# A change to a kernel

A Trainium2 kernel in Tile for eight cores. Each change is traced through the code before it is run; then its result is given, and at the end why.

## The inputs

From the reference program:

~~~python
D_MODEL = 1024
BATCH = 1
SEQ = 1024
DEPTH = 2
N_MIXERS = 2
D_TOK = 3 * D_MODEL // 4
D_MEM = D_MODEL - D_TOK
HG_EXPAND = 128
HG_HEADS = D_TOK // HG_EXPAND
HG_VDIM = D_TOK // HG_HEADS
HG_CHUNK = 64
GM_CHUNK = 128
GM_GROUPS = 6
GM_GDIM = D_TOK // GM_GROUPS
MEM_LEN = 256
MEM_HEADS = 4
MEM_HDIM = D_MEM // MEM_HEADS
D_FF = -(-8 * D_MODEL // (3 * 256)) * 256
N_A = (DEPTH + 1) // 2
N_B = DEPTH // 2
EPS = 1e-6
kernel_name = "hybrid_hgrn2_gmlp_memxattn"
_first_inputs = setup_float32
_narrow_inputs = setup_float32
~~~

The reference program's inputs, by name, type and shape, before any split over the cores:

~~~text
x: bfloat16 [1, 1024, 1024]
mem: bfloat16 [1, 256, 1024]
mix_norm: bfloat16 [2, 1024]
mem_norm: bfloat16 [2, 1024]
w_mem_kv: bfloat16 [2, 1024, 512]
w_out: bfloat16 [2, 1024, 1024]
hg_w_in: bfloat16 [1, 1024, 3328]
hg_lb: bfloat16 [3, 768]
hg_onorm: bfloat16 [1, 768]
gm_w_in: bfloat16 [1, 1024, 1792]
gm_ln_g: bfloat16 [1, 768]
gm_ln_b: bfloat16 [1, 768]
gm_ws: bfloat16 [1, 6, 128, 128]
gm_bs: bfloat16 [1, 6, 128]
ffn_norm: bfloat16 [2, 1024]
w_ffn_in: bfloat16 [2, 1024, 5632]
w_ffn_out: bfloat16 [2, 2816, 1024]
final_norm: bfloat16 [1024]
~~~

## The kernel

This version passes the check below. Parts that the changes do not touch are left out, as marked.

~~~python
import numpy as np
import concourse.bass as bass
import concourse.tile as tile
from concourse import mybir
from concourse.replica_groups import get_cc_xor_peer_info
from concourse.libnrt import logical_to_physical_core_id, PhysicalAddress, get_dma_mask_from_physical
BF = mybir.dt.bfloat16
F32 = mybir.dt.float32
H16 = mybir.dt.float16
U16 = mybir.dt.uint16
ACTF = mybir.ActivationFunctionType
ALU = mybir.AluOpType
AX = mybir.AxisListType
P = 128
D = 1024
KO = 8
NB = 2
T = 256
HPC = 3
DT = 384
FF = 2816
FH = 1408
NFT = 11
EPS = 1e-6
CHUNKS = [(0, 3), (3, 3), (6, 3), (9, 2)]
def input_shard_spec():
    return {
        "x": (None, ("core_a", "core_b"), None),
        "w_ffn_out": (None, "hbm", None),
    }
def _tables():
    tab = np.zeros((8, 20), np.float32)
    for r in range(8):
        j = r // 2
        for i in range(4):
            for m in range(4):
                tab[r, i * 4 + m] = 1.0 if i < m < j else 0.0
            tab[r, 16 + i] = 0.0 if i < j else -1.0e4
    cst = np.zeros((P, 128 + 32), np.float32)
    cst[:, 0:128] = np.eye(P)
    return tab, cst
def _peer(arm, rank):
    base = arm.logical - arm.logical % 8
    phys = logical_to_physical_core_id(base + rank, arm.node_id_4)
    pa = PhysicalAddress.from_phys(phys, node_id=arm.node_id_4)
    return dict(pid=pa.pnc, routing_id=pa.rid, dma_engine_mask=get_dma_mask_from_physical(arm.pa.phys, phys))
def kernel(tc, ins, outs):
    nc = tc.nc
    PSUM = bass.MemoryType.PSUM
    pools = [
        tc.tile_pool(name="cst", bufs=1),
        tc.tile_pool(name="wts", bufs=1),
        tc.tile_pool(name="act", bufs=1),
        tc.tile_pool(name="wrk", bufs=2),
        tc.tile_pool(name="ps", bufs=1, space=PSUM),
# ... lines 56 to 60 left out
def _body(tc, nc, ins, outs, cst, wts, act, wrk, ps):
    V, S, PE, G, SY = nc.vector, nc.scalar, nc.tensor, nc.gpsimd, nc.sync
    tab_np, _ = _tables()
    tab = nc.inline_tensor(tab_np, name="grp_tab")
    STW = 3 * 128 + 6
    st_s = act.tile([P, STW], BF, name="st_s")
    st_r = act.tile([P, 4, STW], BF, name="st_r")
    px = [act.tile([P, D], BF, name=f"px{b}") for b in range(NB)]
    rx = [[act.tile([P, D], BF, name=f"rx{e}{b}") for b in range(NB)] for e in range(2)]
    rx = rx + rx
    ls_s = [act.tile([P, 2], F32, name=f"ls_s{b}") for b in range(NB)]
    ls_r = [act.tile([P, 2], F32, name=f"ls_r{b}") for b in range(NB)]
    gat = [act.tile([P, 3, D], BF, name=f"gat{b}") for b in range(NB)]
    ones = cst.tile([P, 256], BF, name="ones")
    V.memset(ones[:], 1.0)
    ident32 = cst.tile([P, P], F32, name="ident32")
    V.memset(ident32[:], 0.0)
    tri = cst.tile([P, P], F32, name="tri")
    V.memset(tri[:], 1.0)
    rows = cst.tile([48, P], BF, name="rows")
    for n_, name in enumerate(("mix_norm", "ffn_norm", "mem_norm")):
        G.dma_start(out=rows[16 * n_:16 * n_ + 16, :], in_=ins[name][:, :].rearrange("l (k p) -> (l k) p", p=P))
    G.affine_select(out=ident32[:], in_=ident32[:], compare_op=ALU.not_equal, fill=1.0, base=0,
                    pattern=[[-1, P]], channel_multiplier=1)
    G.affine_select(out=tri[:], in_=tri[:], compare_op=ALU.is_ge, fill=0.0, base=0,
                    pattern=[[1, P]], channel_multiplier=-1)
    mhalf = cst.tile([P, 4], F32, name="mhalf")
# ... lines 88 to 90 left out
    ident = cst.tile([P, P], BF, name="ident")
    ident16 = cst.tile([P, P], H16, name="ident16")
# ... lines 93 to 98 left out
    with tc.collective(replica_groups=[list(range(8))], shared_outs=shared, sems=31) as cc:
        ET = mybir.EngineType
# ... lines 101 to 103 left out
def _main(tc, nc, ins, outs, cst, wts, act, wrk, ps, cc, tab, st_s, st_r, px, rx, ls_s, ls_r, gat, ident32, tri, ones, rows, ident, ident16, mhalf):
    V, S, PE, G, SY = nc.vector, nc.scalar, nc.tensor, nc.gpsimd, nc.sync
    POOL = mybir.EngineType.Pool
# ... lines 107 to 109 left out
    def bank(tag, dt=F32, name=None):
        n = 512 if dt == F32 else 1024
        return ps.tile([P, n], dt, tag=tag, bufs={"mm": 3, "acc": 3, "tr": 1, "wu": 1}[tag], name=name or tag)
    xb = [act.tile([P, D], BF, tag=f"xf{b}", name=f"xb{b}") for b in range(NB)]
    SY.dma_start(out=xb[0][:], in_=ins["x"][0, 0:P, :])
    S.dma_start(out=xb[1][:], in_=ins["x"][0, P:2 * P, :])
# ... lines 116 to 124 left out
    def wdma(out, in_):
        d = SY.dma_start(out=out, in_=in_)
        if held:
            tc.add_manual_dep(d.ins, held.pop().ins.name,
                              mybir.DependencyInfo(mybir.DependencyClass.Sync, mybir.DependencyReason.DATA), reason="states first")
        if len(dmas) >= 6:
            tc.add_manual_dep(d.ins, dmas[-6].ins.name,
                              mybir.DependencyInfo(mybir.DependencyClass.Sync, mybir.DependencyReason.DATA), reason="few in flight")
        dmas.append(d)
    def ko(ap):
        return ap.rearrange("(o p) n -> p o n", p=P)
    def slot(name):
        return wts.tile([P, KO * DT], BF, tag="wch", bufs=13, name=name)
    def cols_load(name, parts):
        t = slot(name)
        v = t[:].rearrange("p (o n) -> p o n", o=KO)
        for c, n, src in parts:
            m = 4 if n > P else 2
            for q in range(m):
                o = slice(q * KO // m, (q + 1) * KO // m)
                wdma(v[:, o, c:c + n], ko(src)[:, o, :])
        return v
    row4 = cst.tile([4, DT], BF, name="row4")
# ... lines 148 to 150 left out
    memb = [act.tile([P, D], BF, tag="xbn", bufs=2, name=f"memb{b}") for b in range(2)]
# ... lines 152 to 156 left out
    def load_wm(l):
        qsrc = [(0, P, w0[:, bass.ds(h128 + 3072, P)])] if l == 0 else []
        wm.append(cols_load(f"wm{l}", qsrc + [(P, P, ins["w_mem_kv"][l][:, bass.ds(h128, P)]),
                                       (2 * P, P, ins["w_mem_kv"][l][:, bass.ds(h128 + 256, P)])]))
    load_wm(0)
    wg = cols_load("wg", [(0, DT, w0[:, bass.ds(h384 + 2304, DT)])])
    tabt = cst.tile([P, 20], F32, name="tabt")
    SY.dma_start(out=tabt[:], in_=tab[bass.ds(pid, 1), :].broadcast_to([P, 20]))
    def rsqrt(out, in_, eps, scale=1.0):
        t = wrk.tile([P, 4], F32, tag="rsq", bufs=4, name="rsq")
        n = in_.shape[-1]
        V.tensor_scalar(t[:, 0:n], in_, scale, eps, ALU.mult, ALU.add)
        G.tensor_tensor(out, t[:, 0:n], mhalf[:, 0:n], ALU.pow)
    def n_sq(xt):
        ss = wrk.tile([P, 1], F32, tag="ss", bufs=3, name="ss")
        junk = wrk.tile([P, D], BF, tag="junk", bufs=1, name="junk")
        S.activation(junk[:], xt, ACTF.Square, accum_out=ss[:])
        return ss
    def n_rs(ss):
        r = wrk.tile([P, 1], F32, tag="rstd", bufs=4, name="rstd")
        rsqrt(r[:], ss[:], EPS, 1.0 / D)
        return r
    def n_xn(xt, r, out=None):
        xn = out if out is not None else wrk.tile([P, D], H16, tag="xn", bufs=2, name="xn")[:]
        V.tensor_scalar(xn, xt, r[:], None, ALU.mult)
        return xn
    def t_half(xn, half, tag="mm"):
        pt = bank(tag)
        for k in range(4):
            kk = half * 4 + k
            PE.matmul(pt[:, k * P:(k + 1) * P], lhsT=xn[:, kk * P:(kk + 1) * P], rhs=ident16[:], start=True, stop=True)
        return pt
    def t_evac(pt, half, g, out):
        V.tensor_tensor(out[:, half * 4:half * 4 + 4, :], pt[:].rearrange("p (k t) -> p k t", k=4),
                        g[:, half * 4:half * 4 + 4].unsqueeze(2).to_broadcast([P, 4, P]), ALU.mult)
    def norm_T(xn, g, out):
        for half in range(2):
            t_evac(t_half(xn, half), half, g, out)
    def hT_tile(b, name):
        return act.tile([P, KO, P], H16, tag=f"hT{b}", name=name)
    def mm_k(out, w, c0, n, rhs):
        for k in range(KO):
            PE.matmul(out, lhsT=w[:, k, c0:c0 + n], rhs=rhs[:, k, :], start=(k == 0), stop=(k == KO - 1))
    def send_pair(dst, src, sem, wait=2200):
        for arm in tc.SwitchCoreId([POOL], n=128):
            cc.remote_dma(dst, src, remote_sem=sem, **_peer(arm, (arm.logical % 8) ^ 1))
        cc.wait_inc(sem, 16, acquire=[dst], expected_ns=wait)
    wbank = bank("wu")
    def warm(n):
        for _ in range(n):
            PE.matmul(wbank[:, 0:256], lhsT=ones[:, 0:P], rhs=ones[:, 0:256], start=True, stop=True)
    warm(22)
    ss = [n_sq(xb[b][:]) for b in range(NB)]
    rA = n_rs(ss[0])
# ... lines 211 to 214 left out
    cols = cst.tile([P, 48], F32, name="cols")
# ... lines 216 to 228 left out
    c4 = cst.tile([P, 4, 3], F32, name="c4")
    V.tensor_copy(c4[:], r4[:, 0:12].rearrange("p (k d) -> p d k", d=4))
    hl = c4[:, 0:3, :]
    onrm = cst.tile([P, 3], F32, name="onrm")
    V.tensor_scalar(onrm[:], c4[:, 3, :], 0.5, None, ALU.mult)
    lbt = cst.tile([P, 6, 3], F32, name="lbt")
# ... lines 235 to 242 left out
    def proj_T(w, b):
        t = bank("acc")
        for i in range(HPC):
            mm_k(t[:, i * P:(i + 1) * P], w, i * P, P, hT[b])
        return t[:, 0:DT].rearrange("p (h t) -> p h t", h=HPC)
    mbig = cst.tile([P, 32], F32, name="mbig")
    mdia = cst.tile([P, 32], F32, name="mdia")
    s16 = cst.tile([P, 1], F32, name="s16")
    n16 = cst.tile([P, 1], F32, name="n16")
    mdu = cst.tile([P, 32], mybir.dt.int32, name="mdu")
# ... lines 253 to 260 left out
    scT = act.tile([P, NB, HPC, P], BF, name="scT")
    G.memset(scT[:].rearrange("p b h t -> p (b h t)").bitcast(F32), 0.0)
    kM = [act.tile([P, 2, 256], H16, name=f"kM{l}") for l in range(2)]
    for l in range(2):
        G.memset(kM[l][:].rearrange("p a b -> p (a b)").bitcast(F32), 0.0)
    def n_sq_v(xt):
        ss = wrk.tile([P, 1], F32, tag="ss", bufs=3, name="ssv")
        junk = wrk.tile([P, D], BF, tag="junk", bufs=1, name="junk")
        V.tensor_tensor_reduce(junk[:], xt, xt, 1.0, 0.0, ALU.mult, ALU.add, ss[:])
        return ss
    sg = act.tile([P, D], F32, tag="xr0", name="sg")[:, 0:768].rearrange("p (h t) -> p h t", h=HPC)
# ... lines 272 to 280 left out
    lb = cst.tile([P, 3, 3], F32, name="lb")
# ... lines 282 to 284 left out
    V.tensor_scalar(lb[:, 2, :], lbt[:, 5, :], -1.0, 1.0, ALU.mult, ALU.add)
    def mem_T_mm(k):
        pt = bank("mm")
        for u in range(2):
            for b in range(2):
                PE.matmul(pt[:, u * 256 + b * P:u * 256 + (b + 1) * P], lhsT=xm[b][:, (k + u) * P:(k + u + 1) * P], rhs=ident16[:], start=True, stop=True)
        return pt
    def mem_T_evac(l, mT, k, pt, dve=False):
        for u in range(2):
            if dve:
                V.tensor_scalar(mT[:, k + u, :], pt[:, u * 256:u * 256 + 256], gmem[l][:, k + u:k + u + 1], None, ALU.mult)
                continue
            S.activation(mT[:, k + u, :], pt[:, u * 256:u * 256 + 256], ACTF.Copy, scale=gmem[l][:, k + u:k + u + 1])
    mT0 = act.tile([P, KO, 256], H16, tag="m1", name="mT0")
    lf = [act.tile([P, DT], F32, tag=f"vg{i}", name=f"lf{i}")[:, 0:T] for i in range(2)]
    lf.append(wrk.tile([P, DT], F32, tag="sq", bufs=2, name="lf2")[:, 0:T])
    kT = act.tile([P, HPC, T], BF, tag="kT", name="kT")
    bb = act.tile([P, D], F32, tag="xr1", name="bb")[:, 0:768].rearrange("p (h t) -> p h t", h=HPC)
# ... lines 303 to 307 left out
    xmt = act.tile([P, 2, D], H16, tag="m0", name="xm")
    xm = [xmt[:, b, :] for b in range(2)]
    vt = act.tile([P, NB, DT], BF, name="vt")
    def tok_proj(out, w, hTb):
        for k in range(KO):
            PE.matmul(out, lhsT=hTb[:, k, :], rhs=w[:, k, :], start=(k == 0), stop=(k == KO - 1))
# ... lines 314 to 316 left out
    qT = act.tile([P, HPC, T], BF, name="qT")
    pqs = [proj_T(wq, b) for b in range(2)]
    ek = act.tile([P, HPC, T], BF, tag="x32", name="ek")
    kst = act.tile([P, HPC, T], BF, tag="x16", name="kst")
    def e_kst(i):
        V.tensor_tensor(kst[:, i, :], ek[:, i, :], kT[:, i, :], ALU.mult)
    kps = [bank("mm", BF), bank("tr", BF)]
    ktk = act.tile([P, HPC, NB, P], BF, tag="kb", name="ktk")
    def state_T(i):
        t, o = kps[i // 2], (i % 2) * 256
        for b in range(NB):
            PE.transpose(t[:, o + b * P:o + (b + 1) * P], kst[:, i, b * P:(b + 1) * P], ident[:])
    for i in range(HPC):
        for b in range(NB):
            c = slice(b * P, (b + 1) * P)
            V.tensor_tensor_scan(bb[:, i, c], ones[:, 0:P], lf[i][:, c], 0.0, ALU.mult, ALU.add)
        b2 = bb[:, i, :].rearrange("p (n t) -> p n t", t=P)
        V.tensor_tensor(lf[i].rearrange("p (n t) -> p n t", t=P), b2[:, :, P - 1:P].to_broadcast([P, 2, P]), b2, ALU.subtract)
        if i < 2:
            S.activation(vt[:, i, :], pvs[i][:, 0:DT], ACTF.Copy)
        S.activation(ek[:, i, :], lf[i], ACTF.Exp)
        if i:
            e_kst(i - 1)
            state_T(i - 1)
        if i == 1:
            S.activation(qT[:, :, 0:P], pqs[0], ACTF.Copy)
    dec = act.tile([P, HPC, NB], F32, name="dec")
    blast = bb[:].rearrange("p h (b t) -> p h b t", b=NB)[:, :, :, P - 1]
    ltot = act.tile([P, HPC], F32, name="ltot")
    V.tensor_scalar(xm[0], memb[0][:], rm[0][:], None, ALU.mult)
    e_kst(2)
    S.activation(dec[:], blast, ACTF.Exp)
    S.activation(qT[:, :, P:2 * P], pqs[1], ACTF.Copy)
    V.tensor_copy(ktk[:, 0:2].rearrange("p h b k -> p (h b k)"), kps[0][:, 0:512])
    state_T(2)
    def blk(t, b, u):
        return t[:, :, b * P:(b + 1) * P].rearrange("p h (n two u) -> p h n two u", two=2, u=u)
    def blk1(t, u):
        return t[:, :, :].rearrange("p h (n two u) -> p h n two u", two=2, u=u)
    def lvl_sub(hh, b):
        n = 64 // hh
        d = wrk.tile([P, HPC, P], F32, tag="dd", bufs=6, name=f"d{hh}")
        bv, dv = blk(bb, b, hh), blk1(d, hh)
        ref = bv[:, :, :, 0, hh - 1:hh].to_broadcast([P, HPC, n, hh])
        G.tensor_tensor(dv[:, :, :, 0, :], ref, bv[:, :, :, 0, :], ALU.subtract)
        G.tensor_tensor(dv[:, :, :, 1, :], bv[:, :, :, 1, :], ref, ALU.subtract)
        return d
    def mid_sub(b):
        d = wrk.tile([P, HPC, P], F32, tag="dd", bufs=6, name="db")
        b48 = bb[:, :, b * P:(b + 1) * P].rearrange("p h (n t) -> p h n t", t=16)
        G.tensor_tensor(d[:].rearrange("p h (n t) -> p h n t", t=16), b48, b48[:, :, :, 7:8].to_broadcast([P, HPC, 8, 16]), ALU.subtract)
        return d
    def lvl_exp(d, scale=1.0, e=None):
        e = wrk.tile([P, HPC, P], BF, tag="ee", bufs=4, name="e") if e is None else e
        S.activation(e[:], d, ACTF.Exp, scale=scale)
        return e
    xs = {hh: act.tile([P, HPC, T], BF, tag=f"x{hh}", name=f"x{hh}") for hh in (64, 32)}
    def lvl_mul(hh, b, e):
        ev, ov, kv, qv_ = blk1(e, hh), blk(xs[hh], b, hh), blk(kT, b, hh), blk(qT, b, hh)
        V.tensor_tensor(ov[:, :, :, 0, :], ev[:, :, :, 0, :], kv[:, :, :, 0, :], ALU.mult)
        V.tensor_tensor(ov[:, :, :, 1, :], ev[:, :, :, 1, :], qv_[:, :, :, 1, :], ALU.mult)
# ... lines 378 to 382 left out
    SA = act.tile([P, HPC, P], BF, name="SA")
    Sps = [bank("acc") for _ in range(3)]
    def state_mm(i, b):
        o = Sps[b][:, i * P:(i + 1) * P] if i < 2 else Sps[2][:, b * P:(b + 1) * P]
        PE.matmul(o, lhsT=ktk[:, i, b, :], rhs=vt[:, b, i * P:(i + 1) * P], start=True, stop=True)
        return o
    so = {(i, b): state_mm(i, b) for b in range(NB) for i in range(2)}
    for b in range(NB):
        so[2, b] = state_mm(2, b)
    pq = bank("tr")
    mm_k(pq[:, 0:P], wm[0], 0, P, hT[0])
    mm_k(pq[:, P:2 * P], wm[0], 0, P, hT[1])
    e64 = lvl_exp(d64[:])
    S.activation(SA[:, 0:2, :], Sps[0][:, 0:256].rearrange("p (h v) -> p h v", h=2), ACTF.Copy)
    S.activation(SA[:, 2, :], Sps[2][:, 0:P], ACTF.Copy)
    for i in range(HPC):
        st_last = V.scalar_tensor_tensor(st_s[:, i * P:(i + 1) * P], SA[:, i, :], dec[:, i, 1:2], so[i, 1], ALU.mult, ALU.add)
    V.tensor_scalar(xm[1], memb[1][:], rm[1][:], None, ALU.mult)
    d32 = lvl_sub(32, 0)
    db = mid_sub(0)
    d16 = lvl_sub(16, 0)
    for arm in tc.SwitchCoreId([POOL], n=128):
        r = arm.logical % 8
        for xr_ in (2, 4, 6):
            cc.remote_dma(st_r[:, r // 2, :], st_s[:], remote_sem=sem_st, **_peer(arm, r ^ xr_))
        tot = sum(bin(_peer(arm, r ^ xr_)["dma_engine_mask"]).count("1") for xr_ in (2, 4, 6))
        assert tot == 32, tot
    cc.wait_inc(sem_st, 32, acquire=[st_r[:]])
    eB = []
    for u in range(2):
        t = act.tile([P, D], BF, tag="xbn", bufs=2, name=f"eB{u}")
        eB += [t[:, v * DT:(v + 1) * DT].rearrange("p (h t) -> p h t", h=HPC) for v in range(2)]
    xs[16] = act.tile([P, HPC, T], BF, tag="x16", name="x16")
    qb = act.tile([P, HPC, T], BF, tag="vg0", name="qb")
    kb = act.tile([P, HPC, T], BF, tag="kb", name="kb")
    qst = act.tile([P, HPC, T], BF, tag="vg1", name="qst")
    qm0 = act.tile([P, T], H16, name="qm0")
    bs = [slice(b * P, (b + 1) * P) for b in range(NB)]
    vM = []
    def mem_k_mm(l, mT):
        pk = bank("mm")
        mm_k(pk[:, 0:256], wm[l], P, P, mT)
        return pk
    def mem_v_mm(l, mT, pk):
        for mt in range(2):
            for k in range(KO):
                PE.matmul(pk[:, 256 + mt * P:256 + (mt + 1) * P], lhsT=mT[:, k, mt * P:(mt + 1) * P], rhs=wm[l][:, k, 256:384],
                          start=(k == 0), stop=(k == KO - 1))
    def mem_kv_evac(l, pk):
        kk = kM[l]
        vv = act.tile([P, 2, P], H16, name=f"vM{l}")
        for hh in range(2):
            S.activation(kk[64 * hh:64 * hh + 64, hh, :], pk[64 * hh:64 * hh + 64, 0:256], ACTF.Copy)
        S.activation(vv[:], pk[:, 256:512].rearrange("p (a d) -> p a d", a=2), ACTF.Copy)
        vM.append(vv)
    ldt = act.tile([P, 4, HPC], F32, name="ldt")
    wl = act.tile([P, 2, 3, HPC], F32, name="wl")
    tmp = wrk.tile([P, 3, HPC, 4], F32, tag="wltmp", bufs=1, name="wltmp")
    def weights():
        V.tensor_tensor(ldt[:], st_r[:, :, 384:387], st_r[:, :, 387:390], ALU.add)
        V.tensor_tensor(tmp[:], ldt[:].rearrange("p m h -> p h m").unsqueeze(1).to_broadcast([P, 3, 3, 4]),
                        tabt[:, 0:12].rearrange("p (i m) -> p i m", i=3).unsqueeze(2).to_broadcast([P, 3, 3, 4]), ALU.mult)
        V.tensor_reduce(wl[:, 0], tmp[:], axis=AX.X, op=ALU.add)
        V.tensor_tensor(wl[:, 0], wl[:, 0], tabt[:, 16:19].unsqueeze(2).to_broadcast([P, 3, 3]), ALU.add)
        S.activation(wl[:, 0], wl[:, 0], ACTF.Exp)
        V.tensor_tensor(wl[:, 1], wl[:, 0], dec[:, :, 0].unsqueeze(1).to_broadcast([P, 3, 3]), ALU.mult)
    sw = act.tile([P, NB, 3, HPC, P], BF, name="sw")
    def weigh(b):
        for eng, s0, s1 in (((V, 0, 1), (G, 2, 3), (V, 1, 2)) if b == 0 else ((G, 0, 3),)):
            eng.tensor_tensor(sw[:, b, s0:s1], st_r[:, s0:s1, 0:DT].rearrange("p s (h v) -> p s h v", h=HPC),
                              wl[:, b, s0:s1].unsqueeze(3).to_broadcast([P, s1 - s0, HPC, P]), ALU.mult)
    def scores_mm(b):
        x64, x32, x16 = xs[64], xs[32], xs[16]
        pa = bank("acc")
        pbc = bank("acc" if b else "mm")
        t0 = b * P
        for i in range(HPC):
            c = i * P
            PE.matmul(pa[0:64, c + 64:c + 128], lhsT=x64[:, i, t0:t0 + 64], rhs=x64[:, i, t0 + 64:t0 + 128], start=True, stop=True)
        for i in range(HPC):
            c = i * P
            for u in range(2):
                o = 64 * u
                PE.matmul(pa[o:o + 32, c + o + 32:c + o + 64], lhsT=x32[:, i, t0 + o:t0 + o + 32],
                          rhs=x32[:, i, t0 + o + 32:t0 + o + 64], start=True, stop=True)
        for i in range(HPC):
            for u in range(4):
                o = 32 * u
                PE.matmul(pbc[o:o + 32, i * 32:i * 32 + 32], lhsT=x16[:, i, t0 + o:t0 + o + 32],
                          rhs=x16[:, i, t0 + o:t0 + o + 32], start=True, stop=True, tile_position=(0, o))
        for i in range(HPC):
            for u in range(4):
                o = 32 * u
                PE.matmul(pbc[o:o + 32, 128 + i * 32:128 + i * 32 + 32], lhsT=kb[:, i, t0 + o:t0 + o + 32],
                          rhs=qb[:, i, t0 + o:t0 + o + 32], start=True, stop=True, tile_position=(0, o))
        return pa, pbc
    def scores_evac(b, pa, pbc):
        pa3 = pa[:, 0:384].rearrange("p (h t) -> p h t", h=3)
        dd = wrk.tile([P, HPC, 32], F32, tag="dcomp", bufs=2, name="dcomp")
        V.tensor_tensor(dd[:], pbc[:, 0:96].rearrange("p (h t) -> p h t", h=3), mbig[:].unsqueeze(1).to_broadcast([P, 3, 32]), ALU.mult)
        V.copy_predicated(dd[:], mdu[:].unsqueeze(1).to_broadcast([P, 3, 32]), pbc[:, 128:224].rearrange("p (h t) -> p h t", h=3))
        for u in range(4):
            o = 32 * u
            if u % 2:
                S.activation(scT[o:o + 32, b, :, o:o + 32], dd[o:o + 32, :, :], ACTF.Copy)
            else:
                G.tensor_copy(scT[o:o + 32, b, :, o:o + 32], dd[o:o + 32, :, :])
        S.activation(scT[0:64, b, :, 64:128], pa3[0:64, :, 64:128], ACTF.Copy)
        V.tensor_copy(scT[0:32, b, :, 32:64], pa3[0:32, :, 32:64])
        V.tensor_copy(scT[64:96, b, :, 96:128], pa3[64:96, :, 96:128])
    def attn_mm(l, qmb, tag="acc"):
        pscore = bank(tag)
        PE.matmul(pscore[:], lhsT=qmb, rhs=kM[l][:].rearrange("p h m -> p (h m)"), start=True, stop=True)
        return pscore[:].rearrange("p (h m) -> p h m", h=2)
    def attn_max(s3):
        nm = wrk.tile([P, 4], F32, tag="nm", bufs=2, name="nm")
        V.tensor_reduce(nm[:, 0:2], s3, axis=AX.X, op=ALU.max)
        V.tensor_scalar(nm[:, 0:2], nm[:, 0:2], -0.125, None, ALU.mult)
        return nm
    def attn_exp(s3, nm):
        pr = wrk.tile([P, 2, 256], H16, tag="pr", bufs=2, name="pr")
        for hh in range(2):
            S.activation(pr[:, hh, :], s3[:, hh, :], ACTF.Exp, scale=0.125, bias=nm[:, hh:hh + 1], accum_out=nm[:, 2 + hh:3 + hh])
        return pr
    def attn_div(nm, pr):
        V.reciprocal(nm[:, 2:4], nm[:, 2:4])
        for hh in range(2):
            V.tensor_scalar(pr[:, hh, :], pr[:, hh, :], nm[:, 2 + hh:3 + hh], None, ALU.mult)
    def attn_T(pr):
        pT = bank("tr", H16)
        for hh in range(2):
            for mt in range(2):
                PE.transpose(pT[:, (hh * 2 + mt) * P:(hh * 2 + mt + 1) * P], pr[:, hh, mt * P:(mt + 1) * P], ident16[:])
        return pT
    def attn_Tc(pT):
        prT = wrk.tile([P, 4, P], H16, tag="prT", bufs=2, name="prT")
        V.tensor_copy(prT[:].rearrange("p a t -> p (a t)"), pT[:, 0:512])
        return prT
    def attn_o(l, prT, out):
        po = bank("mm")
        for hh in range(2):
            for mt in range(2):
                PE.matmul(po[64 * hh:64 * hh + 64, 0:P], lhsT=vM[l][:, mt, 64 * hh:64 * hh + 64], rhs=prT[:, hh * 2 + mt, :],
                          start=(mt == 0), stop=(mt == 1))
        S.activation(out, po[:, 0:P], ACTF.Copy)
    hd = [act.tile([P, 4, P], BF, tag=f"hd{b}", name=f"hd0{b}") for b in range(NB)]
    gts = [act.tile([P, DT], BF, tag=f"uT{b}", name=f"gate{b}") for b in range(NB)]
    def g_proj(b):
        pg = bank("acc")
        tok_proj(pg[:, 0:DT], wg, hT[b])
        return pg
    gth = {}
    def g_tanh(b, pg):
        gth[b] = wrk.tile([P, DT], F32, tag="sq", bufs=2, name="gth")
        S.activation(gth[b][:], pg[:, 0:DT], ACTF.Tanh, scale=0.5)
    def g_mul(b, pg):
        V.scalar_tensor_tensor(gts[b][:], gth[b][:], 1.0, pg[:, 0:DT], ALU.add, ALU.mult)
    def hg_mm(b):
        po = bank("acc")
        for i in range(HPC):
            o = po[:, i * P:(i + 1) * P]
            c = slice(i * P, (i + 1) * P)
            PE.matmul(o, lhsT=scT[:, b, i, :], rhs=vt[:, b, c], start=True, stop=False)
            if b:
                PE.matmul(o, lhsT=qst[:, i, P:2 * P], rhs=SA[:, i, :], start=False, stop=False)
            for s_ in range(3):
                PE.matmul(o, lhsT=qst[:, i, b * P:(b + 1) * P], rhs=sw[:, b, s_, i, :], start=False, stop=(s_ == 2))
        return po
    def hg_norm(b, po):
        sq = wrk.tile([P, DT], F32, tag="sq", bufs=2, name="sq")
        S.activation(sq[:], po[:, 0:DT], ACTF.Square)
        ss = wrk.tile([P, 3], F32, tag="ss3", bufs=2, name="ss3")
        V.tensor_reduce(ss[:], sq[:].rearrange("p (h v) -> p h v", h=3), axis=AX.X, op=ALU.add)
        r3 = wrk.tile([P, 3], F32, tag="r3", bufs=2, name="r3")
        rsqrt(r3[:], ss[:], EPS, 1.0 / P)
        return r3
    def hg_gate(b, po, r3):
        og = wrk.tile([P, DT], BF, tag="og", bufs=2, name="og")
        for i in range(HPC):
            c = slice(i * P, (i + 1) * P)
            V.scalar_tensor_tensor(og[:, c], po[:, c], r3[:, i:i + 1], gts[b][:, c], ALU.mult, ALU.mult)
        return og
    def hg_outT(b, og):
        pT = bank("tr", BF)
        for i in range(HPC):
            PE.transpose(pT[:, i * P:(i + 1) * P], og[:, i * P:(i + 1) * P], ident[:])
        V.tensor_tensor(hd[b][:, 0:3, :], pT[:, 0:384].rearrange("p (h t) -> p h t", h=3),
                        onrm[:].unsqueeze(2).to_broadcast([P, 3, P]), ALU.mult)
    held.append(st_last)
    load_wm(1)
    def load_wo(l):
        w = slot(f"wo{l}")
        v = w[:].rearrange("p (k n) -> p k n", k=3)
        m = wts.tile([P, D], BF, tag="wom", bufs=2, name=f"wom{l}")
        src = ins["w_out"][l, bass.ds(h384, DT), :].rearrange("(k p) n -> p k n", p=P)
        for k in range(3):
            wdma(v[:, k, :], src[:, k, :])
        wdma(m[:], ins["w_out"][l, bass.ds(h128 + 768, P), :])
        return lambda k, c: v[:, k, c] if k < 3 else m[:, c]
    def load_ffi(l):
        r = []
        for (c0, n) in CHUNKS:
            r.append([cols_load(f"ffi{l}{c0}{gu}", [(0, n * P, ins["w_ffn_in"][l][:, bass.ds(h1408 + (gu * FF + c0 * P), n * P)])])
                      for gu in range(2)])
        return r
    def load_ffo(l):
        r = []
        for (c0, n) in CHUNKS:
            v = slot(f"ffo{l}{c0}")[:].rearrange("p (k n) -> p k n", k=3)
            for k in range(n):
                wdma(v[:, k, :], ins["w_ffn_out"][l, (c0 + k) * P:(c0 + k + 1) * P, :])
            r.append(v)
        return r
    wo0 = load_wo(0)
    lng = cst.tile([P, 2, DT], BF, name="lng")
    SY.dma_start(out=lng[:, 0, :], in_=ins["gm_ln_g"][0:1, bass.ds(h384, DT)].broadcast_to([P, DT]))
    SY.dma_start(out=lng[:, 1, :], in_=ins["gm_ln_b"][0:1, bass.ds(h384, DT)].broadcast_to([P, DT]))
    h3 = SY.snap(h * 3)
    wsr = cst.tile([P, HPC, P], BF, name="wsr")
    SY.dma_start(out=wsr[:], in_=ins["gm_ws"][0, bass.ds(h3, 3), :, :].rearrange("g t s -> t g s"))
    bsr = cst.tile([1, DT], BF, name="bsr")
    SY.dma_start(out=bsr[:], in_=ins["gm_bs"][0:1, bass.ds(h3, 3), :].rearrange("o g t -> o (g t)"))
    gfin = cst.tile([P, D], BF, name="gfin")
    SY.dma_start(out=gfin[:], in_=ins["final_norm"][0:D].unsqueeze(0).broadcast_to([P, D]))
    ffi0 = load_ffi(0)
    ffo0 = load_ffo(0)
    wv1 = cols_load("wv1", [(0, DT, w1[:, bass.ds(h384 + 768, DT)])])
    wqm1 = wts.tile([P, KO, P], BF, tag="wom", bufs=2, name="wqm1")
    wdma(wqm1[:], ko(w1[:, bass.ds(h128 + 1536, P)]))
    wu1 = cols_load("wu1", [(0, DT, w1[:, bass.ds(h384, DT)])])
    wo1 = load_wo(1)
    ffi1 = load_ffi(1)
    ffo1 = load_ffo(1)
    pms = {k: mem_T_mm(k) for k in (0, 2, 4)}
    pg0 = g_proj(0)
    e32 = lvl_exp(d32[:])
    S.preload_act_table_set("exp_and_others")
    V.tensor_scalar(db[:], db[:], 80.0, -80.0, ALU.min, ALU.max)
    lvl_mul(64, 0, e64)
    e1 = lvl_exp(db[:])
    lvl_mul(32, 0, e32)
    e16 = lvl_exp(d16[:])
    V.tensor_tensor(qb[:, :, bs[0]], e1[:], qT[:, :, bs[0]], ALU.mult)
    e2 = lvl_exp(db[:], -1.0)
    lvl_mul(16, 0, e16)
    mem_T_evac(0, mT0, 0, pms[0])
    mem_T_evac(0, mT0, 2, pms[2], True)
    V.tensor_tensor(kb[:, :, bs[0]], e2[:], kT[:, :, bs[0]], ALU.mult)
    mem_T_evac(0, mT0, 4, pms[4])
    mem_T_evac(0, mT0, 6, mem_T_mm(6), True)
    eq = lvl_exp(bb[:, :, bs[0]])
    S.activation(qm0[:], pq[:, 0:256], ACTF.Copy)
    d64 = lvl_sub(64, 1)
    d32 = lvl_sub(32, 1)
    db1 = mid_sub(1)
    d16 = lvl_sub(16, 1)
    pa0, pbc0 = scores_mm(0)
    pk0 = mem_k_mm(0, mT0)
    mem_v_mm(0, mT0, pk0)
    V.tensor_tensor(qst[:, :, bs[0]], eq[:], qT[:, :, bs[0]], ALU.mult)
    scores_evac(0, pa0, pbc0)
    g_tanh(0, pg0)
    mem_kv_evac(0, pk0)
    sA = attn_mm(0, qm0[:, bs[0]], "mm")
    warm(4)
    weights()
    nmA = attn_max(sA)
    weigh(0)
    g_mul(0, pg0)
    prA = attn_exp(sA, nmA)
    po0 = hg_mm(0)
    mT1 = act.tile([P, KO, 256], H16, tag="m1", name="mT1")
    pms = {k: mem_T_mm(k) for k in (0, 2)}
    r30 = hg_norm(0, po0)
    attn_div(nmA, prA)
    mem_T_evac(1, mT1, 0, pms[0])
    mem_T_evac(1, mT1, 2, pms[2])
    pT = attn_T(prA)
    og0 = hg_gate(0, po0, r30)
    prT = attn_Tc(pT)
    pms = {k: mem_T_mm(k) for k in (4, 6)}
    mem_T_evac(1, mT1, 4, pms[4])
    warm(3)
    mem_T_evac(1, mT1, 6, pms[6])
    hg_outT(0, og0)
    attn_o(0, prT, hd[0][:, 3, :])
    pk1 = mem_k_mm(1, mT1)
    xr = [act.tile([P, D], F32, tag=f"xr{b}", name=f"xr{b}") for b in range(NB)]
    HS = [slice(0, 512), slice(512, 768), slice(768, 1024)]
    XS = [slice(0, 512), slice(512, 1024)]
    def send_parts(e, b, parts):
        for arm in tc.SwitchCoreId([POOL], n=128):
            to = _peer(arm, (arm.logical % 8) ^ 1)
            for p in parts:
                cc.remote_dma(rx[e][b][:, HS[p]], px[b][:, HS[p]], remote_sem=sem_x[e][b][p], **to)
        for p in parts:
            cc.wait_inc(sem_x[e][b][p], 16, acquire=[rx[e][b][:, HS[p]]], expected_ns=2200)
    fins = {}
    def fin1(b, half):
        if half == 0:
            fins[b] = wrk.tile([P, 3], F32, tag="ss2", bufs=3, name="ssf")
        V.tensor_tensor(xr[b][:, HS[half]], xr[b][:, HS[half]], rx[3][b][:, HS[half]], ALU.add)
        sq_half(xr[b], half, fins[b])
    def reduce_pair(e, b, mms, res_in):
        last = e == 3 and b == 1
        for p, sl_ in enumerate(HS):
            acc = bank("acc")
            a_ = acc[:, 0:sl_.stop - sl_.start]
            mms(a_, p)
            S.activation(px[b][:, sl_], a_, ACTF.Copy)
            V.tensor_tensor(xr[b][:, sl_], res_in[:, sl_], a_, ALU.add)
            if (p, last) == (1, True):
                send_parts(e, b, (0, 1))
                fin1(b, 0)
        send_parts(e, b, (2,) if last else (0, 1, 2))
    def out_proj(e, b, w, hdb, res):
        def mms(acc, p):
            for k in range(4):
                PE.matmul(acc, lhsT=hdb[:, k, :], rhs=w(k, HS[p]),
                          start=(k == 0), stop=(k == 3))
        reduce_pair(e, b, mms, res)
    hTn, ab = {}, {}
    def sq_half(xt, half, ss):
        junk = wrk.tile([P, D], BF, tag="junk", bufs=1, name="junk")
        S.activation(junk[:, HS[half]], xt[:, HS[half]], ACTF.Square, accum_out=ss[:, half:half + 1])
    def rs_halves(ss):
        t = wrk.tile([P, 4], F32, tag="rsq", bufs=4, name="rsq")
        r = wrk.tile([P, 1], F32, tag="rstd", bufs=4, name="rstd")
        V.tensor_scalar(t[:, 0:1], ss[:, 0:1], 1.0 / D, EPS, ALU.mult, ALU.add)
        V.tensor_scalar(t[:, 1:2], ss[:, 1:2], 1.0 / D, t[:, 0:1], ALU.mult, ALU.add)
        V.tensor_scalar(t[:, 2:3], ss[:, 2:3], 1.0 / D, t[:, 1:2], ALU.mult, ALU.add)
        G.tensor_tensor(r[:], t[:, 2:3], mhalf[:, 0:1], ALU.pow)
        return r
    def ab1(e, b, half):
        if half == 0:
            ab[b] = (act.tile([P, D], BF, tag="xbn", bufs=2, name=f"xn{e}{b}"), wrk.tile([P, 3], F32, tag="ss2", bufs=3, name="ss2"), e)
        t, ss, _ = ab[b]
        V.tensor_tensor(t[:, HS[half]], xr[b][:, HS[half]], rx[e][b][:, HS[half]], ALU.add)
        sq_half(t, half, ss)
    def ab2(b):
        t, ss, e = ab[b]
        ab[b] = (t, rs_halves(ss))
    def ab5(e, b):
        G.tensor_tensor(xr[b][:], xr[b][:], rx[e][b][:], ALU.add)
    def ab3(b):
        t, r = ab[b]
        xn = wrk.tile([P, D], H16, tag="xn", bufs=2, name="xn")
        for sl_ in XS:
            V.tensor_scalar(xn[:, sl_], t[:, sl_], r[:], None, ALU.mult)
        ab[b] = xn[:]
    def ab4(b, g, tag="acc"):
        hTn[b] = hT_tile(b, "hn")
        p0, p1 = t_half(ab[b], 0, tag), t_half(ab[b], 1, tag)
        t_evac(p0, 0, g, hTn[b])
        for k in range(4, 8):
            S.activation(hTn[b][:, k, :], p1[:, (k - 4) * P:(k - 3) * P], ACTF.Copy, scale=g[:, k:k + 1])
    def hooks(e, b, g, ks=(0, 1, 2, 4)):
        return {("i", ks[0]): [lambda: ab1(e, b, 0), lambda: ab1(e, b, 1)], ("i", ks[1]): [lambda: ab1(e, b, 2), lambda: ab2(b)],
                ("i", ks[2]): [lambda: ab3(b), lambda: ab5(e, b)], ("i", ks[3]): [lambda: ab4(b, g)]}
    def ffn_in(l, b, hTb, ffi, hk={}, tanh=False):
        aT = act.tile([P, 16, P], BF, tag=f"m{b}", name=f"aT{l}{b}")
        tiles = [(ci, c0, j) for ci, (c0, n) in enumerate(CHUNKS) for j in range(n)]
        pts = {}
        def evac(p):
# ... lines 747 to 749 left out
            aTv = aT[:, 2 * p:2 * p + n, :].rearrange("p u t -> p (u t)")
            sgt = wrk.tile([P, 256], F32, tag="sgt", bufs=2, name="sgt")
            if tanh:
                S.activation(sgt[:, 0:n * P], gate, ACTF.Tanh, scale=0.5)
                V.scalar_tensor_tensor(sgt[:, 0:n * P], sgt[:, 0:n * P], 1.0, gate, ALU.add, ALU.mult)
                V.scalar_tensor_tensor(aTv, sgt[:, 0:n * P], 0.5, up, ALU.mult, ALU.mult)
            else:
                S.activation(sgt[:, 0:n * P], gate, ACTF.Silu)
                V.tensor_tensor(aTv, sgt[:, 0:n * P], up, ALU.mult)
        early = (2,) if tanh else ()
        for c, (ci, c0, j) in enumerate(tiles):
            p, u = c // 2, c % 2
            if u == 0:
                pts[p] = bank("mm")
            for gu in range(2):
                mm_k(pts[p][:, gu * 256 + u * P:gu * 256 + (u + 1) * P], ffi[ci][gu], j * P, P, hTb)
            last = u == 1 or c == NFT - 1
            if last and p in early:
                evac(p)
            for f in hk.get(("i", c), ()):
                f()
            if last and p not in early:
                evac(p)
        return aT
    def ffn_out(l, e, b, aT, ffo, hk={}):
        for f in hk.get(("o", 0, -1), ()):
            f()
        def mms(acc, p):
            for ci, (c0, n) in enumerate(CHUNKS):
                for j in range(n):
                    c = c0 + j
                    PE.matmul(acc, lhsT=aT[:, c, :], rhs=ffo[ci][:, j, HS[p]],
                              start=(c == 0), stop=(c == NFT - 1))
                    for f in hk.get(("o", p, c), ()):
                        f()
        reduce_pair(e, b, mms, xr[b])
    out_proj(0, 0, wo0, hd[0], xb[0])
    weigh(1)
    mem_v_mm(1, mT1, pk1)
    for p in range(3):
        ab1(0, 0, p)
    ab2(0)
    ab3(0)
    warm(20)
    ab4(0, gffn[0])
    mem_kv_evac(1, pk1)
    hB = {}
    wsT = cst.tile([P, HPC, P], BF, name="wsT")
    def b_0():
        ab5(0, 0)
        V.tensor_scalar(db1[:], db1[:], 80.0, -80.0, ALU.min, ALU.max)
        hB["s"] = attn_mm(0, qm0[:, bs[1]])
        hB["pg"] = g_proj(1)
        hB["e64"], hB["e32"] = lvl_exp(d64[:]), lvl_exp(d32[:])
        lvl_exp(db1[:], e=eB[1])
        hB["nm"] = attn_max(hB["s"])
        lvl_mul(64, 1, hB["e64"])
        lvl_mul(32, 1, hB["e32"])
    def b_1():
        lvl_exp(d16[:], e=eB[0])
        lvl_exp(db1[:], -1.0, e=eB[2])
        hB["pr"] = attn_exp(hB["s"], hB["nm"])
        g_tanh(1, hB["pg"])
        lvl_exp(bb[:, :, bs[1]], e=eB[3])
        lvl_mul(16, 1, eB[0])
        V.tensor_tensor(qb[:, :, bs[1]], eB[1], qT[:, :, bs[1]], ALU.mult)
        V.tensor_tensor(kb[:, :, bs[1]], eB[2], kT[:, :, bs[1]], ALU.mult)
    def b_2():
        attn_div(hB["nm"], hB["pr"])
        g_mul(1, hB["pg"])
        V.tensor_tensor(qst[:, :, bs[1]], eB[3], qT[:, :, bs[1]], ALU.mult)
    def b_3():
        hB["sc"] = scores_mm(1)
        hB["prT"] = attn_Tc(attn_T(hB["pr"]))
        scores_evac(1, *hB["sc"])
    def b_4():
        attn_o(0, hB["prT"], hd[1][:, 3, :])
        wsp = bank("tr", BF)
        for g in range(HPC):
            PE.transpose(wsp[:, g * P:(g + 1) * P], wsr[:, g, :], ident[:])
        V.tensor_tensor(wsT[:], wsp[:, 0:384].rearrange("p (g t) -> p g t", g=3), tri[:].unsqueeze(1).to_broadcast([P, 3, P]), ALU.mult)
    def b_5():
        hB["po"] = hg_mm(1)
        hB["r3"] = hg_norm(1, hB["po"])
    def b_6():
        hB["og"] = hg_gate(1, hB["po"], hB["r3"])
    def b_7():
        hg_outT(1, hB["og"])
    hd1 = [act.tile([P, 4, P], BF, tag=f"hd{b}", name=f"hd1{b}") for b in range(NB)]
    vg, uT, qm1, pvv, puu, at = {}, {}, {}, {}, {}, {}
    def mix_v_mm(b):
        pv = bank("acc")
        tok_proj(pv[:, 0:DT], wv1, hTn[b])
        pvv[b] = pv
    def mix_v(b):
        pv = pvv[b]
        vg[b] = act.tile([P, DT], F32, tag=f"vg{b}", name=f"vg{b}")
        S.activation(vg[b][:], pv[:, 0:DT], ACTF.Gelu)
        st6 = wrk.tile([P, 6], F32, tag="st6", bufs=2, name="st6")
        V.bn_stats(st6[:], vg[b][:])
        V.bn_aggr(ls_s[b][:], st6[:])
        send_pair(ls_r[b][:], ls_s[b][:], sem_ls[b], None)
    def mix_q(b):
        pq_ = bank("tr")
        mm_k(pq_[:, 0:P], wqm1, 0, P, hTn[b])
        qm1[b] = act.tile([P, P], H16, name=f"qm1{b}")
        V.tensor_copy(qm1[b][:], pq_[:, 0:P])
    def mix_u_mm(b):
        pu = bank("acc")
        for i in range(HPC):
            mm_k(pu[:, i * P:(i + 1) * P], wu1, i * P, P, hTn[b])
        puu[b] = pu
    def mix_u(b):
        pu = puu[b]
        uT[b] = act.tile([P, HPC, P], BF, tag=f"uT{b}", name=f"uT{b}")
        S.activation(uT[b][:], pu[:, 0:384].rearrange("p (h t) -> p h t", h=3), ACTF.Gelu)
    def mix_ln1(b):
        sm = wrk.tile([P, 4], F32, tag="sm", bufs=2, name="sm")
        V.tensor_tensor(sm[:, 0:2], ls_s[b][:], ls_r[b][:], ALU.add)
        V.tensor_tensor(sm[:, 2:3], ls_s[b][:, 0:1], ls_r[b][:, 0:1], ALU.subtract)
        V.tensor_scalar(sm[:, 0:2], sm[:, 0:2], 0.5, None, ALU.mult)
        V.tensor_tensor(sm[:, 3:4], sm[:, 2:3], sm[:, 2:3], ALU.mult)
        V.scalar_tensor_tensor(sm[:, 1:2], sm[:, 3:4], 0.25, sm[:, 1:2], ALU.mult, ALU.add)
        rsqrt(sm[:, 3:4], sm[:, 1:2], EPS)
        vc = wrk.tile([P, DT], F32, tag="sq", bufs=2, name="vc")
        V.scalar_tensor_tensor(vc[:], vg[b][:], sm[:, 0:1], lng[:, 0, :], ALU.subtract, ALU.mult)
        return sm, vc
    def mix_ln2(b, sm, vc):
        vn = wrk.tile([P, DT], BF, tag="og", bufs=2, name="vn")
        V.scalar_tensor_tensor(vn[:], vc[:], sm[:, 3:4], lng[:, 1, :], ALU.mult, ALU.add)
        return vn
    def mix_sp(b, vn):
        psv = bank("mm")
        for g in range(HPC):
            o = psv[:, g * P:(g + 1) * P]
            PE.matmul(o, lhsT=vn[:, g * P:(g + 1) * P], rhs=wsT[:, g, :], start=True, stop=False)
            PE.matmul(o, lhsT=ones[0:1, 0:P], rhs=bsr[:, g * P:(g + 1) * P], start=False, stop=True)
        V.tensor_tensor(hd1[b][:, 0:3, :], uT[b][:], psv[:, 0:384].rearrange("p (g t) -> p g t", g=3), ALU.mult)
    def at_max(b):
        at[b] = [at[b], attn_max(at[b])]
    def at_exp(b):
        at[b] = [at[b][1], attn_exp(*at[b])]
    def at_T(b):
        at[b] = attn_Tc(attn_T(at[b][1]))
    def table(name):
        return lambda: S.preload_act_table_set(name)
    def m1_in(b):
        mix_v_mm(b)
        mix_v(b)
        mix_q(b)
        mix_u_mm(b)
        mix_u(b)
        S.preload_act_table_set("exp_and_others")
        at[b] = attn_mm(1, qm1[b][:])
    def m1_ln1(b):
        vn[b] = mix_ln1(b)
    def m1_ln2(b):
        vn[b] = mix_ln2(b, *vn[b])
    def m1_ao(b):
        attn_o(1, at[b], hd1[b][:, 3, :])
        mix_sp(b, vn[b])
    def m1_hooks(b, g):
        return {
# ... lines 913 to 920 left out
            ("o", 1, 4): [do(ab3, b)],
            ("o", 2, 4): [do(ab4, b, g, "mm")],
        }
    vn = {}
    def merge(*ds):
        r = {}
        for d in ds:
            for k, v in d.items():
                r.setdefault(k, []).extend(v)
        return r
    def do(f, *a):
        return lambda: f(*a)
    hk = {("i", 0): [b_0], ("i", 1): [b_1], ("i", 2): [b_2, b_3], ("i", 3): [b_4], ("i", 4): [b_5], ("i", 6): [b_6], ("i", 7): [b_7]}
    hk.update({
        ("i", 8): [do(out_proj, 0, 1, wo0, hd[1], xb[1])],
        ("o", 0, 0): [do(ab1, 0, 1, 0), do(ab1, 0, 1, 1)],
        ("o", 0, 2): [do(ab1, 0, 1, 2), do(ab2, 1)],
        ("o", 0, 9): [do(ab3, 1)],
        ("o", 1, 6): [do(ab4, 1, gffn[0], "mm")],
    })
    aT = ffn_in(0, 0, hTn[0], ffi0, hk, True)
    S.preload_act_table_set("gelu_and_others")
    ffn_out(0, 1, 0, aT, ffo0, hk)
    ab5(0, 1)
    hk = merge(hooks(1, 0, gmix[1]), m1_hooks(0, gffn[1]))
    aT = ffn_in(0, 1, hTn[1], ffi0, hk, True)
    ffn_out(0, 1, 1, aT, ffo0, hk)
    S.preload_act_table_set("gelu_and_others")
    ab5(2, 0)
    hk = merge(hooks(1, 1, gmix[1]), m1_hooks(1, gffn[1]))
    aT = ffn_in(1, 0, hTn[0], ffi1, hk, True)
    ffn_out(1, 3, 0, aT, ffo1, hk)
    S.preload_act_table_set("silu_and_others")
    def fin2(b):
        rs = rs_halves(fins[b])
        fin = act.tile([P, D], BF, tag=f"xf{b}", name=f"fin{b}")
        for half, sl_ in enumerate(XS):
            V.scalar_tensor_tensor(fin[:, sl_], xr[b][:, sl_], rs[:], gfin[:, sl_], ALU.mult, ALU.mult)
        for arm in tc.SwitchCoreId([POOL], n=128):
            r = arm.logical % 8
            for half, sl_ in enumerate(XS):
                if r >= 2 and r % 2 == b:
                    cc.remote_dma(gat[b][:, r // 2 - 1, sl_], fin[:, sl_], remote_sem=sem_g[b][half], **_peer(arm, 0))
                elif r == 0:
                    base = arm.logical
                    tot = 0
                    for q in range(2 + b, 8, 2):
                        sp = logical_to_physical_core_id(base + q, arm.node_id_4)
                        tot += bin(get_dma_mask_from_physical(sp, arm.pa.phys)).count("1")
                    cc.wait_inc(sem_g[b][half], tot, acquire=[gat[b][:, :, sl_]])
        o = outs[0][0].rearrange("(j b p) n -> b p j n", b=2, p=P)[b]
        SY.dma_start(out=o[:, 0, :], in_=fin[:])
        for half, sl_ in enumerate(XS):
            (SY if half else S).dma_start(out=o[:, 1:4, sl_], in_=gat[b][:, :, sl_])
    ab5(2, 1)
    aT = ffn_in(1, 1, hTn[1], ffi1, {("i", 0): [do(fin1, 0, 0), do(fin1, 0, 1)], ("i", 2): [do(fin1, 0, 2)], ("i", 4): [do(fin2, 0)]})
# ... lines 977 to 981 left out
~~~

## The check

Each version is built for the chip and then run in the instruction-level simulator with its race detector on. The run must end, and the outputs must be finite and agree with the reference within bounds. A version can fail by a data race, a semaphore race, a deadlock, NaN or inf, wrong values, a read of memory that it has not written, or a refusal by the build. The simulator fills memory that was never written with NaN and refuses most reads of bytes that still belong to an earlier tile. Tile gives a tile its slot at its first write; tiles of one tag take their slots in the order in which the code first writes them, while other ready work may be reordered; a deadlock over slots is found when the kernel is built. The race detector takes semaphore waits and drains, with what follows from them, as order. Queue order serves between TensorE's matmuls and transposes, except in the row-tile case below; on another engine it does not order a compute instruction's write after an earlier compute instruction's read, whatever the distance. It also counts as data races, when nothing orders them, two engines on one PSUM bank and 32-partition quadrant, reads included; two matmuls from different row tiles of one tiling mode into one bank and quadrant; and two Pool instructions in which different Q7 cores both read or both write the same 16 partitions, the cores being counted from each operand's start partition. A wait on an engine's compute instruction covers its earlier compute instructions. Most reads of SBUF or PSUM bytes last written under another tensor's name are refused, padding included.

## Change 1, to the kernel above

~~~diff
--- before.py
+++ after.py
@@ -428,11 +428,12 @@
             for k in range(KO):
                 PE.matmul(pk[:, 256 + mt * P:256 + (mt + 1) * P], lhsT=mT[:, k, mt * P:(mt + 1) * P], rhs=wm[l][:, k, 256:384],
                           start=(k == 0), stop=(k == KO - 1))
-    def mem_kv_evac(l, pk):
+    def mem_k_evac(l, pk):
         kk = kM[l]
-        vv = act.tile([P, 2, P], H16, name=f"vM{l}")
         for hh in range(2):
             S.activation(kk[64 * hh:64 * hh + 64, hh, :], pk[64 * hh:64 * hh + 64, 0:256], ACTF.Copy)
+    def mem_v_evac(l, pk):
+        vv = act.tile([P, 2, P], H16, name=f"vM{l}")
         S.activation(vv[:], pk[:, 256:512].rearrange("p (a d) -> p a d", a=2), ACTF.Copy)
         vM.append(vv)
     ldt = act.tile([P, 4, HPC], F32, name="ldt")
@@ -445,10 +446,11 @@
         V.tensor_reduce(wl[:, 0], tmp[:], axis=AX.X, op=ALU.add)
         V.tensor_tensor(wl[:, 0], wl[:, 0], tabt[:, 16:19].unsqueeze(2).to_broadcast([P, 3, 3]), ALU.add)
         S.activation(wl[:, 0], wl[:, 0], ACTF.Exp)
+    def weights_b():
         V.tensor_tensor(wl[:, 1], wl[:, 0], dec[:, :, 0].unsqueeze(1).to_broadcast([P, 3, 3]), ALU.mult)
     sw = act.tile([P, NB, 3, HPC, P], BF, name="sw")
     def weigh(b):
-        for eng, s0, s1 in (((V, 0, 1), (G, 2, 3), (V, 1, 2)) if b == 0 else ((G, 0, 3),)):
+        for eng, s0, s1 in (((V, 0, 1), (G, 2, 3), (G, 1, 2)) if b == 0 else ((G, 0, 3),)):
             eng.tensor_tensor(sw[:, b, s0:s1], st_r[:, s0:s1, 0:DT].rearrange("p s (h v) -> p s h v", h=HPC),
                               wl[:, b, s0:s1].unsqueeze(3).to_broadcast([P, s1 - s0, HPC, P]), ALU.mult)
     def scores_mm(b):
@@ -476,11 +478,13 @@
                 PE.matmul(pbc[o:o + 32, 128 + i * 32:128 + i * 32 + 32], lhsT=kb[:, i, t0 + o:t0 + o + 32],
                           rhs=qb[:, i, t0 + o:t0 + o + 32], start=True, stop=True, tile_position=(0, o))
         return pa, pbc
-    def scores_evac(b, pa, pbc):
-        pa3 = pa[:, 0:384].rearrange("p (h t) -> p h t", h=3)
+    def scores_dd(b, pbc):
         dd = wrk.tile([P, HPC, 32], F32, tag="dcomp", bufs=2, name="dcomp")
         V.tensor_tensor(dd[:], pbc[:, 0:96].rearrange("p (h t) -> p h t", h=3), mbig[:].unsqueeze(1).to_broadcast([P, 3, 32]), ALU.mult)
         V.copy_predicated(dd[:], mdu[:].unsqueeze(1).to_broadcast([P, 3, 32]), pbc[:, 128:224].rearrange("p (h t) -> p h t", h=3))
+        return dd
+    def scores_evac(b, pa, dd):
+        pa3 = pa[:, 0:384].rearrange("p (h t) -> p h t", h=3)
         for u in range(4):
             o = 32 * u
             if u % 2:
@@ -629,43 +633,47 @@
     mem_T_evac(0, mT0, 2, pms[2], True)
     V.tensor_tensor(kb[:, :, bs[0]], e2[:], kT[:, :, bs[0]], ALU.mult)
     mem_T_evac(0, mT0, 4, pms[4])
-    mem_T_evac(0, mT0, 6, mem_T_mm(6), True)
-    eq = lvl_exp(bb[:, :, bs[0]])
-    S.activation(qm0[:], pq[:, 0:256], ACTF.Copy)
+    pms[6] = mem_T_mm(6)
     d64 = lvl_sub(64, 1)
     d32 = lvl_sub(32, 1)
     db1 = mid_sub(1)
     d16 = lvl_sub(16, 1)
+    weights()
     pa0, pbc0 = scores_mm(0)
+    eq = lvl_exp(bb[:, :, bs[0]])
+    dd0 = scores_dd(0, pbc0)
+    weights_b()
+    mem_T_evac(0, mT0, 6, pms[6], True)
     pk0 = mem_k_mm(0, mT0)
+    V.tensor_tensor(qst[:, :, bs[0]], eq[:], qT[:, :, bs[0]], ALU.mult)
+    scores_evac(0, pa0, dd0)
+    weigh(0)
+    S.activation(qm0[:], pq[:, 0:256], ACTF.Copy)
+    g_tanh(0, pg0)
+    mem_k_evac(0, pk0)
+    po0 = hg_mm(0)
+    sA = attn_mm(0, qm0[:, bs[0]], "mm")
     mem_v_mm(0, mT0, pk0)
-    V.tensor_tensor(qst[:, :, bs[0]], eq[:], qT[:, :, bs[0]], ALU.mult)
-    scores_evac(0, pa0, pbc0)
-    g_tanh(0, pg0)
-    mem_kv_evac(0, pk0)
-    sA = attn_mm(0, qm0[:, bs[0]], "mm")
-    warm(4)
-    weights()
+    g_mul(0, pg0)
     nmA = attn_max(sA)
-    weigh(0)
-    g_mul(0, pg0)
+    r30 = hg_norm(0, po0)
     prA = attn_exp(sA, nmA)
-    po0 = hg_mm(0)
+    mem_v_evac(0, pk0)
     mT1 = act.tile([P, KO, 256], H16, tag="m1", name="mT1")
     pms = {k: mem_T_mm(k) for k in (0, 2)}
-    r30 = hg_norm(0, po0)
     attn_div(nmA, prA)
     mem_T_evac(1, mT1, 0, pms[0])
     mem_T_evac(1, mT1, 2, pms[2])
+    warm(8)
     pT = attn_T(prA)
+    prT = attn_Tc(pT)
     og0 = hg_gate(0, po0, r30)
-    prT = attn_Tc(pT)
+    attn_o(0, prT, hd[0][:, 3, :])
     pms = {k: mem_T_mm(k) for k in (4, 6)}
     mem_T_evac(1, mT1, 4, pms[4])
-    warm(3)
+    warm(6)
     mem_T_evac(1, mT1, 6, pms[6])
     hg_outT(0, og0)
-    attn_o(0, prT, hd[0][:, 3, :])
     pk1 = mem_k_mm(1, mT1)
     xr = [act.tile([P, D], F32, tag=f"xr{b}", name=f"xr{b}") for b in range(NB)]
     HS = [slice(0, 512), slice(512, 768), slice(768, 1024)]
@@ -790,9 +798,10 @@
         ab1(0, 0, p)
     ab2(0)
     ab3(0)
-    warm(20)
+    warm(34)
     ab4(0, gffn[0])
-    mem_kv_evac(1, pk1)
+    mem_k_evac(1, pk1)
+    mem_v_evac(1, pk1)
     hB = {}
     wsT = cst.tile([P, HPC, P], BF, name="wsT")
     def b_0():
@@ -820,15 +829,15 @@
         V.tensor_tensor(qst[:, :, bs[1]], eB[3], qT[:, :, bs[1]], ALU.mult)
     def b_3():
         hB["sc"] = scores_mm(1)
+        scores_evac(1, hB["sc"][0], scores_dd(1, hB["sc"][1]))
+    def b_4():
         hB["prT"] = attn_Tc(attn_T(hB["pr"]))
-        scores_evac(1, *hB["sc"])
-    def b_4():
-        attn_o(0, hB["prT"], hd[1][:, 3, :])
         wsp = bank("tr", BF)
         for g in range(HPC):
             PE.transpose(wsp[:, g * P:(g + 1) * P], wsr[:, g, :], ident[:])
         V.tensor_tensor(wsT[:], wsp[:, 0:384].rearrange("p (g t) -> p g t", g=3), tri[:].unsqueeze(1).to_broadcast([P, 3, P]), ALU.mult)
     def b_5():
+        attn_o(0, hB["prT"], hd[1][:, 3, :])
         hB["po"] = hg_mm(1)
         hB["r3"] = hg_norm(1, hB["po"])
     def b_6():
~~~

### Trace

1. The diff, hunk by hunk.
- `mem_kv_evac` is split into `mem_k_evac` (kM, `pk[...,0:256]`) and `mem_v_evac` (vM, `pk[:, 256:512]`).
- `weights` loses its last line to `weights_b` (`wl[:, 1]`). `weigh(0)` moves its s=1 slice from V to G.
- `scores_evac` is split: `scores_dd` makes the `dcomp` tile, and `scores_evac` takes it.
- The main sequence is reordered: `weights`, `eq`, `hg_mm`, `mem_v_mm`, `attn_o` and the evacuations move. This touches tags mm, acc, tr, sq, ee, dcomp and m1. The `warm` counts change.
- Tail: `warm(34)`, and both evacuation halves for l=1.
- Hooks: `attn_T`/`attn_Tc` move from b_3 to b_4, `attn_o` from b_4 to b_5.

2. Can the three mm banks run into a cycle? The order of first writes is pms0, pms2, pms4, pms6, pbc0, pk0, sA, then mT1's 0 and 2, then `attn_o`'s po, then 4 and 6. pms6 needs pms0 gone, and `mem_T_evac(0, mT0, 0, pms[0])` stands earlier. pbc0 takes pms2's slot, also evacuated earlier. pk0 takes pms4's, evacuated by `mem_T_evac(0, mT0, 4, pms[4])`. All three are then held: pms6, pbc0, pk0. sA needs one back: `scores_dd(0, pbc0)` ends pbc0 and `mem_T_evac(0, mT0, 6, pms[6], True)` ends pms6, both written above sA. The later evacuation of pms6 therefore does not block it.

3. Next mm trips: mT1's tile 0 takes the other freed slot. Tile 2 needs pk0 or sA back. `attn_exp(sA, nmA)` and `mem_v_evac(0, pk0)` both stand before that `mem_T_mm`, and `mem_v_mm` precedes them on the tensor queue. po needs a slot: mT1's tiles 0 and 2 have been evacuated above. Tiles 4 and 6 and pk1 follow with evacuations in between. Every wait points backwards.

4. acc: Sps held three; `st_last` and the SA copies release them. pg0, pa0 and po0 are the next three, so po0 does not need `g_mul(0, pg0)`, which now comes after `hg_mm(0)`. It fits exactly three slots, with pa0 read by `scores_evac` beforehand as well. out_proj's acc tiles come after `g_mul` and `hg_gate`.

5. tr: pq lives until `S.activation(qm0[:], pq[:, 0:256], ...)`, which moved down. Is another tr tile first written before that? `mem_T_mm` uses mm, `hg_mm` acc and `attn_mm(..., "mm")` mm; the next tr is `attn_T(prA)`, after the qm0 copy. `attn_Tc(pT)` then precedes `hg_outT`'s tile. That order is backward throughout.

6. PSUM bank sharing on pk0: does TensorE write columns 256:512 while ScalarE reads 0:256? In the new order `mem_k_evac(0, pk0)` precedes `mem_v_mm(0, mT0, pk0)`, and both touch one bank on all quadrants. The Trainium skill on PSUM says such overlap is an error whatever the columns. The accesses belong to one tile and Tile serialises two engines on one bank within a tensor, so mem_v_mm waits for the copies. The `start` of the v groups clears bits over the bank, but the K group has finished; the two v groups run one after the other, each with its own start and stop. Closed.

7. Who writes each moved read first? `weights()` reads st_r, after `cc.wait_inc(sem_st, 32, acquire=[st_r[:]])`, which stands well above; each core issues its sends before that wait, so no core holds back these sends for that wait. It reads tabt, loaded early. `weights_b` reads `wl[:, 0]` after the Exp, and dec, written earlier. `weigh(0)` follows both. `attn_mm` needs `kM[0]`: `mem_k_evac` is above. `attn_o(0, prT, ...)` needs `vM[0]`: `mem_v_evac` has appended it. `mem_k_mm(0, mT0)` needs slices 6 and 7 of mT0, evacuated on the line before.

8. mT1 shares tag m1 with mT0 (one slot). Its first write is `mem_T_evac(1, mT1, 0, ...)`; mT0's last reader, `mem_v_mm(0, mT0, pk0)`, is now late but still above it. No stale bytes.

9. `hg_mm(0)` reads scT, qst, vt and sw. The qst multiply, `scores_evac` and `weigh(0)` all precede it. x64, x32, x16, qb and kb for block 0 are written above `scores_mm(0)`. qst reads eq, now made after `scores_mm` but before the multiply.

10. wrk rings. ee (4): e64, e32, e1, e16, e2, eq keep their order; e2 and eq reuse e64 and e32, consumed by `lvl_mul`. sq (2): lf2, gth0, sq0, gth1; sq0 reuses lf2, long read, and gth1 reuses gth0, whose `g_mul` is above. dcomp (2) holds two tiles in all. dd keeps its order.

11. The Pool slice: `(G, 1, 2)` reads st_r and wl and writes `sw[:, 0, 1:2]`, all SBUF, starting at partition 0 on 128 partitions. Each Q7 core stays on its own partitions, and the output is disjoint from s=2. The operands have the same form as the (2,3) slice, so it is legal. It reads no PSUM. The Pool copies in `scores_evac` start at partition 64 for u=2, where other Q7 cores serve the same partitions than in `weigh`; the (2,3) slice already stood behind these copies in the kernel above, which passes, so the pair is not new.

12. Hooks. b_3: `scores_mm(1)` takes two acc tiles; s ended in b_1's `attn_exp` and pg in b_2's `g_mul`. b_4: attn_T takes tr, attn_Tc frees it, then wsp. b_5, at c=4: pts[2] is open, pts[0] and pts[1] were evacuated at c=1 and c=3, so po gets a slot. `hd[1][:, 3, :]` is written at c=4 and read by out_proj at c=8. `hB["prT"]` is set in b_4 before b_5.

13. l=1: `mem_v_mm(1, mT1, pk1)` still precedes both evacuations; the vM order stays 0, 1. `warm` writes only wbank, with start and stop each time. Lines 913-920 of m1_hooks are left out; the printed callers of the renamed functions are all updated.

14. Arithmetic: the same operations on the same operands; only order and one engine change. Tanh and Exp stay in the set preloaded by `preload_act_table_set("exp_and_others")`, which the Trainium skill on activation tables lists as holding both.

15. Weighing: no fault was followed to a failure. The riskiest new access is `mem_v_mm` writing pk0's bank next to ScalarE's read of the K half; Tile's order within the one tile closes it. The slot order is next, and steps 2 to 5 close it. The forecast is that the version passes.

Verdict before the run: it passes the check (chance of passing: 90 in 100).

### Result

The version passed the check.

## Why change 1 passed

A near version read memory that it had not written, or went out of bounds:

~~~text
concourse.bass_interp.WorkerFailure: Worker process crashed during simulation: 1 (exit code 1), 2 (exit code 1), 3 (exit code 1), 4 (exit code 1), 5 (exit code 1), 6 (exit code 1), 7 (exit code 1), 8 (exit code 1)
Worker 1 raised RuntimeError: Attempt to read data for sbuf tensor mT0_369 (id: 68) accessed memory that's uninitialized
(The other workers' errors are in this exception's `raised`, and on stderr.)
~~~

From that version to this one:

~~~diff
--- before.py
+++ after.py
@@ -641,9 +641,9 @@
     weights()
     pa0, pbc0 = scores_mm(0)
-    pk0 = mem_k_mm(0, mT0)
     eq = lvl_exp(bb[:, :, bs[0]])
     dd0 = scores_dd(0, pbc0)
     weights_b()
     mem_T_evac(0, mT0, 6, pms[6], True)
+    pk0 = mem_k_mm(0, mT0)
     V.tensor_tensor(qst[:, :, bs[0]], eq[:], qT[:, :, bs[0]], ALU.mult)
     scores_evac(0, pa0, dd0)
~~~

The easiest place to break is the read of `mT0` by `mem_k_mm(0, mT0)`. `mm_k` runs k over all eight slices of `mT0`. Slices 6 and 7 are written only by `mem_T_evac(0, mT0, 6, pms[6], True)`, and the change separates that evacuation from its matmuls: `pms[6] = mem_T_mm(6)` stays where the joint call stood, while the evacuation drops below `scores_mm(0)`, `scores_dd` and `weights_b()`.

The line that keeps it right is `pk0 = mem_k_mm(0, mT0)`, placed directly after that evacuation. Tile takes dependencies from the accesses in the order in which the code writes them. A read written after its producer waits for it; a read written before it has no producer to wait for.

The near version differs only in this. It has `pk0 = mem_k_mm(0, mT0)` straight after `pa0, pbc0 = scores_mm(0)`, ahead of the evacuation. The k = 6 and 7 matmuls then read slices that nothing had yet written, and the message names that tensor: "sbuf tensor mT0_369 ... accessed memory that's uninitialized". Likely the k = 6 read is the one that stopped it, since the message gives no index. `mem_v_mm(0, mT0, pk0)` reads the same slices, but is written later still.

The trace in hindsight. The forecast was right. Step 7 decided it: "`mem_k_mm(0, mT0)` needs slices 6 and 7 of mT0, evacuated on the line before" is the fact on which the near version failed. Step 15 nevertheless ranked the pk0 bank as riskiest and did not name this read.

Step 10 recounts too: "dcomp (2) holds two tiles in all" holds, and its sq order "lf2, gth0, sq0, gth1" also recounts correctly. The ring counts of steps 2 to 5 recount as stated: three mm, three acc, one tr.

The pass settles the doubts on slots in steps 2 to 5 and on the bank in step 6 for the checker; the chip is not run. Step 13 noted left-out lines of `m1_hooks`, and nothing rested on them.

To carry over. When a change separates a tile's last partial write from the matmuls that fill its PSUM source, check that every reader looping over the whole tile is still written after that write, since Tile orders a read only behind writes that precede it in the code.
